# A change to a kernel

A Trainium2 kernel in Tile for eight cores. Each change is traced through the code before it is run; then its result is given, and at the end why.

## The inputs

From the reference program:

~~~python
D_MODEL = 1024
BATCH = 1
SEQ = 1024
DEPTH = 1
N_BRANCH = 4
BW = 256
EPS = 1e-6
RWKV_HEADS = 4
RWKV_HEAD = BW // RWKV_HEADS
RWKV_DECAY_LORA = 64
RWKV_A_LORA = 64
RWKV_SHIFT_WIDTH = 3 * BW + RWKV_DECAY_LORA + RWKV_A_LORA
RWKV_LN_EPS = 64e-5
HGRN_HEADS = 4
HGRN_EXPAND = BW // HGRN_HEADS
HGRN_VHEAD = BW // HGRN_HEADS
HGRN_CHUNK = 64
RET_HEADS = 4
RET_VHEAD = BW // RET_HEADS
RET_QKHEAD = RET_VHEAD // 2
RET_QK = RET_HEADS * RET_QKHEAD
RET_CHUNK = 128
ROPE_BASE = 10000.0
LRU_BLOCKS = 4
LRU_BLOCK = BW // LRU_BLOCKS
CONV_WIDTH = 4
LRU_C = 8.0
IN_SPLITS = (
    BW, BW, BW, RWKV_DECAY_LORA, RWKV_A_LORA, BW,
    BW, BW, BW, BW,
    RET_QK, RET_QK, BW, BW,
    BW, BW,
    N_BRANCH * D_MODEL,
)
IN_WIDTH = sum(IN_SPLITS)
kernel_name = "hybrid_rwkv7_hgrn2_retnet_rglru_trunk"
~~~

The reference program's inputs, by name, type and shape, before any split over the cores:

~~~text
x: bfloat16 [1, 1024, 1024]
c: bfloat16 [1, 1024]
norm_g: bfloat16 [1, 1024]
w_mod: bfloat16 [1, 1024, 3072]
b_mod: bfloat16 [1, 3072]
w_in: bfloat16 [1, 1024, 7552]
rwkv_mu: bfloat16 [1, 896]
rwkv_w0: bfloat16 [1, 256]
rwkv_w2: bfloat16 [1, 64, 256]
rwkv_a0: bfloat16 [1, 256]
rwkv_a2: bfloat16 [1, 64, 256]
rwkv_kk: bfloat16 [1, 256]
rwkv_ka: bfloat16 [1, 256]
rwkv_rk: bfloat16 [1, 256]
rwkv_ln_g: bfloat16 [1, 256]
rwkv_ln_b: bfloat16 [1, 256]
hgrn_lb: bfloat16 [1, 256]
hgrn_norm_g: bfloat16 [1, 256]
ret_norm_g: bfloat16 [1, 256]
lru_conv_w: bfloat16 [1, 4, 256]
lru_conv_b: bfloat16 [1, 256]
lru_wa: bfloat16 [1, 4, 64, 64]
lru_ba: bfloat16 [1, 256]
lru_wx: bfloat16 [1, 4, 64, 64]
lru_bx: bfloat16 [1, 256]
lru_lam: bfloat16 [1, 256]
w_branch: bfloat16 [1, 4, 256, 1024]
w_out: bfloat16 [1, 1024, 1024]
final_g: bfloat16 [1024]
~~~

## The kernel

This version passes the check below. Parts that the changes do not touch are left out, as marked.

~~~python
import ml_dtypes
import numpy as np
import concourse.bass as bass
from concourse import mybir
from concourse.libnrt import PhysicalAddress, get_dma_mask_from_physical, logical_to_physical_core_id
BF = mybir.dt.bfloat16
F32 = mybir.dt.float32
U16 = mybir.dt.uint16
AF = mybir.ActivationFunctionType
OP = mybir.AluOpType
ds = bass.ds
HALO = 4
W = 128 + HALO
LEVELS = (64, 32, 16, 8, 4, 2, 1)
def input_shard_spec():
    return {
        "x": (None, ("core_a", "core_b", "hbm"), None),
        "w_mod": (None, None, ("core_a", "core_b", "hbm")),
        "b_mod": (None, ("core_a", "core_b", "hbm")),
    }
class _Pack:
    def __init__(self):
        self.parts, self.at, self.n = [], {}, 0
    def add(self, name, arr):
        arr = np.asarray(arr, dtype=np.float64).reshape(128, -1)
        self.at[name] = (self.n, self.n + arr.shape[1])
        self.parts.append(arr)
        self.n += arr.shape[1]
    def array(self):
        return np.concatenate(self.parts, axis=1)
def _tables():
# ... lines 32 to 37 left out
    hm = np.zeros((128, 7, 64))
    for li, m in enumerate(LEVELS):
        c = np.arange(64)
        blk = c // m
# ... lines 42 to 85 left out
def kernel(tc, ins, outs):
    nc = tc.nc
    V, A, G, T = nc.vector, nc.scalar, nc.gpsimd, nc.tensor
# ... lines 89 to 96 left out
    with ExitStack() as es:
# ... lines 98 to 100 left out
        def S(shape, dt, name, tag=None):
            return sb.tile(shape, dt, name=name, tag=tag or name)
        def P2(name):
            return ps.tile([128, 512], F32, name=name, tag="mm", bufs=2)
        def PG(name):
            return ps.tile([128, 512], F32, name=name, tag="g", bufs=6)
# ... lines 107 to 122 left out
        win = ins["w_in"][0].rearrange("(k p) n -> p k n", p=128)
        gw = S([128, 4096], BF, "gw")
        ws = []
        off0 = pid_sp + ((pid_sp + 1) // 8) * 4
        off1 = pid_sp + 9 + (pid_sp + 6) // 8 + ((pid_sp + 5) // 8) * 4 + ((pid_sp + 3) // 8) * 4
        off2 = pid_sp + 7 + ((pid_sp + 6) // 8) * 6 + ((pid_sp + 4) // 8) * 4 + ((pid_sp + 2) // 8) * 3
        offs = (off0, off1, off2)
        def load_ws(q):
            w = gw[:, 1024 * q:1024 * q + 1024].rearrange("p (k n) -> p k n", k=8)
            ws.append(w)
            return nc.sync.dma_start(w, win[:, :, ds(nc.sync.snap(offs[q] * 128), 128)])
        load_ws(0)
        PR = S([37, 128], BF, "PR")
        at = {}
        r = 0
        for key, n in (("rwkv_mu", 7), ("rwkv_w0", 2), ("rwkv_a0", 2), ("rwkv_kk", 2), ("rwkv_ka", 2), ("rwkv_rk", 2),
                       ("lru_lam", 2), ("lru_conv_w", 8), ("lru_conv_b", 2), ("lru_ba", 2), ("lru_bx", 2),
                       ("hgrn_norm_g", 2), ("ret_norm_g", 2)):
            src = ins[key][0]
            src = src.flatten().rearrange("(r c) -> r c", c=128)
            nc.sync.dma_start(PR[r:r + n, :], src)
            at[key] = r
            r += n
        lora = S([128, 256], BF, "lora")
        nc.sync.dma_start(lora[0:64, :], ins["rwkv_w2"][0])
        nc.sync.dma_start(lora[64:128, :], ins["rwkv_a2"][0])
        load_ws(1)
        load_ws(2)
        CB = S([128, cb.n], BF, "CB")
        nc.sync.dma_start(CB[:], cb_d[:])
        CU = S([128, cu.n], U16, "CU")
        nc.sync.dma_start(CU[:], cu_d[:])
        def cbs(name):
            a, b = cb.at[name]
            return CB[:, a:b]
        xg = S([128, 2, 8, 4, 128], BF, "xg", tag="gH")
        modr = S([128, 8, 3], F32, "modr")
        dst = [S([128, 8, W], BF, "dst%d" % s) for s in range(3)]
        mgd = S([128, 8, 512], BF, "mgd")
        SRx = S([128, 8, 128], F32, "SRx")
        SR = SRx[:].bitcast(BF)
        SHx = S([128, 8, 102], F32, "SHx")
        SH = SHx[:].bitcast(BF)
        big = S([128, 2, 8, 512], BF, "big")
        cc = es.enter_context(tc.collective(
            replica_groups=[list(range(8))],
            shared_outs=[xg[:], modr[:], dst[0][:], dst[1][:], dst[2][:], mgd[:], SRx[:], SHx[:], big[:]], sems=14))
        def gather(i, o, src):
            inc = cc.remote_dma_broadcast_einops(o[:], src[:], remote_sem=cc.sems[i], repeat="R p f -> S p R f")
            cc.wait_inc(cc.sems[i], 16, acquire=[o[:]])
        def a2a(i, o, src):
            cc.remote_dma_broadcast_einops(o[:], src, remote_sem=cc.sems[i], rearrange="R p S f -> S p R f")
            cc.wait_inc(cc.sems[i], 16, acquire=[o[:]])
        mh = S([128, 8], F32, "mh")
        G.memset(mh[:], -0.5)
        eps6 = S([128, 1], F32, "eps6")
        G.memset(eps6[:], 1e-6)
        eps64 = S([128, 1], F32, "eps64")
        G.memset(eps64[:], 64e-5)
        zeros = S([128, 512], BF, "zeros")
        def zero_ps(t, n):
            T.matmul(t[:, 0:n], lhsT=zeros[:, 0:128], rhs=zeros[:, 0:n], start=True, stop=True, skip_group_check=True)
        def mm(o, l, r_, start=True, stop=True):
            T.matmul(o, lhsT=l, rhs=r_, start=start, stop=stop, skip_group_check=True)
        def keep_warm(t, n, rhs=None):
            for _ in range(n):
                if rhs is None:
                    T.matmul(t[:, 0:512], lhsT=zeros[:, 0:128], rhs=zeros[:, 0:512], start=True, stop=True, skip_group_check=True)
                else:
                    T.matmul(t[:, 0:512], lhsT=ident, rhs=rhs, start=True, stop=True, skip_group_check=True)
        ALL = {mybir.EngineType.PE, mybir.EngineType.DVE, mybir.EngineType.Activation, mybir.EngineType.Pool}
        front = tc.manual_schedule(engines=ALL)
        front.__enter__()
# ... lines 196 to 199 left out
        cth = S([128, 8], F32, "cth")
        A.activation(cth[:], c_sb[:], AF.Tanh, scale=0.5)
        csl = S([128, 8], F32, "csl")
        V.scalar_tensor_tensor(csl[:], cth[:], 1.0, c_sb[:], OP.add, OP.mult)
# ... lines 204 to 206 left out
        scr = [wk.tile([128, 1024], BF, name="scr", tag="scr", bufs=2) for _ in range(2)]
# ... lines 208 to 214 left out
        V.tensor_scalar(dg[:], ident, rs[:], None, OP.mult)
        xl = gw[:, 3072:4096].rearrange("p (a k t) -> p a k t", a=2, k=4)
        modp = P2("modp")
        mods = S([128, 3], F32, "mods")
        sends = []
        def share(i, o, src):
            cc.remote_dma_broadcast_einops(o, src, remote_sem=cc.sems[i], repeat="R p k t -> S p R k t")
            sends.append(cc.last_trigger)
        tps = [PG("xtp") for _ in range(2)]
        for hf in range(2):
            for q in range(4):
                k = 4 * hf + q
                T.matmul(tps[hf][:, 128 * q:128 * q + 128], lhsT=xo[:, 128 * k:128 * k + 128], rhs=dg[:], start=True, stop=True)
        for hf in range(2):
            i_ = tps[hf][:].rearrange("p (q t) -> p q t", q=4)
            A.copy(xl[:, hf, 0:2], i_[:, 0:2])
            V.tensor_copy(xl[:, hf, 2:4], i_[:, 2:4])
        for i in range(3):
            for k in range(8):
                T.matmul(modp[:, i:i + 1], lhsT=wmod[:, k, 128 * i:128 * i + 128], rhs=sc[:, k:k + 1], start=(k == 0), stop=False, skip_group_check=True)
            T.matmul(modp[:, i:i + 1], lhsT=bm[0:1, 128 * i:128 * i + 128], rhs=one1[:], start=False, stop=True, skip_group_check=True)
        V.tensor_copy(mods[:], modp[:, 0:3])
        share(7, xg[:, 0], xl[:, 0])
        cc.remote_dma_broadcast_einops(modr[:], mods[:], remote_sem=cc.sems[0], repeat="R p f -> S p R f")
        share(8, xg[:, 1], xl[:, 1])
        last_send = sends[-1].ins
        cc.wait_inc(cc.sems[0], 16, acquire=[modr[:]])
        cc.wait_inc(cc.sems[7], 16, acquire=[xg[:, 0]])
        cc.wait_inc(cc.sems[8], 16, acquire=[xg[:, 1]])
        lw = S([128, 2, 2, 128], BF, "lw")
        G.memset(lw[:], 0.0)
        G.memset(zeros[:], 0.0)
        SC = S([128, 8, 128], BF, "SC")
# ... lines 248 to 260 left out
        LH = S([128, 2, 9], F32, "LH")
# ... lines 262 to 273 left out
        ngp = ps.tile([128, 1024], BF, name="ngp", tag="mm", bufs=2)
# ... lines 275 to 280 left out
        V.scalar_tensor_tensor(gk[:], md[:, 8:16], 1.0, ngt[:], OP.add, OP.mult)
        def hn(k):
            return xg[:, k // 4, :, k % 4, :]
        def modulate(k):
            if k % 4 == 2:
                A.activation(hn(k), hn(k), AF.Identity, bias=md[:, k:k + 1], scale=gk[:, k:k + 1])
            else:
                V.tensor_scalar(hn(k), hn(k), gk[:, k:k + 1], md[:, k:k + 1], OP.mult, OP.add)
        halves = [[(P2 if q == 0 else PG)("u%d" % q) for _ in range(2)] for q in range(3)]
        def project(q, ks):
            for k in ks:
                for hf in range(2):
                    T.matmul(halves[q][hf][:].rearrange("p (r t) -> p r t", r=4), lhsT=ws[q][:, k, :], rhs=hn(k)[:, 4 * hf:4 * hf + 4, :], start=(k == 0), stop=(k == 7), skip_group_check=True)
        def features(q):
            u = usrc[q]
            for hf in range(2):
                o = u[:, 4 * hf:4 * hf + 4, HALO:W]
                i_ = halves[q][hf][:].rearrange("p (q t) -> p q t", q=4)
                if hf == 0 or q == 2:
                    A.copy(o, i_)
                else:
                    V.tensor_copy(o, i_)
            (G if q == 2 else V).tensor_copy(u[:, 1:8, 0:HALO], u[:, 0:7, 128:W])
            a2a(1 + q, dst[q], u)
            return cc.last_trigger.ins
        def after(send, *dmas):
            for d in dmas:
                tc.add_manual_dep(d.ins, send.name, mybir.DependencyInfo(mybir.DependencyClass.Sync, mybir.DependencyReason.DATA), reason="load behind an exchange")
# ... lines 309 to 315 left out
        sent = features(0)
        wmg = big[:, 1]
        after(sent, nc.sync.dma_start(wmg, win[:, :, ds(nc.sync.snap(pid_sp * 512 + 3456), 512)]))
        prp = ps.tile([128, 1024], BF, name="prp", tag="mm", bufs=2)
        T.transpose(prp[:, 0:37], PR[:], ident[0:37, 0:37])
        PT = S([128, 37], F32, "PT")
        V.tensor_copy(PT[:], prp[:, 0:37])
        def par(key, i=0, n=1):
            return PT[:, at[key] + i:at[key] + i + n]
# ... lines 325 to 330 left out
        HP = S([128, 8], F32, "HP")
        V.tensor_scalar(HP[:, 0:4], PT[:, at["rwkv_w0"]:at["rwkv_w0"] + 4], 0.5, None, OP.mult)
        V.tensor_scalar(HP[:, 4:8], PT[:, at["lru_ba"]:at["lru_ba"] + 4], 0.5, None, OP.mult)
        KA = S([128, 4], F32, "KA")
        V.tensor_scalar(KA[:, 0:2], par("rwkv_ka", 0, 2), 0.5, None, OP.mult)
        V.tensor_scalar(KA[:, 2:4], par("rwkv_ka", 0, 2), -0.5, 1.0, OP.mult, OP.add)
        NG = S([128, 4], F32, "NG")
# ... lines 338 to 344 left out
        PC = S([128, 514], BF, "PC")
        gCs = S([128, 9], F32, "gCs")
        after(sent, nc.sync.dma_start(wl[:, :, 0:256], win[:, :, 1664:1920]),
              nc.sync.dma_start(wl[:, :, 256:512], win[:, :, 2432:2688]),
              nc.sync.dma_start(PC[:], pc_d[ds(pid_sp, 1), :, :].rearrange("o p f -> p (o f)")),
              nc.sync.dma_start(gCs[:], gc_d[ds(pid_sp, 1), :, :].rearrange("o p f -> p (o f)")))
        for gi, key in enumerate(("lru_wa", "lru_wx")):
            wv = ins[key][0].rearrange("(p h) i j -> h i p j", h=2)
            for hf in range(2):
# ... lines 354 to 359 left out
        SUM = SUMx[:].bitcast(BF)
        SUHx = S([128, 102], F32, "SUHx")
        SUH = SUHx[:].bitcast(BF)
        SUHf = SUHx[:, 96:102]
        mxa, mxb = P2("mxa"), P2("mxb")
        def shifted(o, q):
            mm(o, ident, d0[:, q, cur], start=True, stop=False)
            mm(o, mud[:, q, 0, :], d0[:, q, prev], start=False, stop=False)
            mm(o, mud[:, q, 1, :], d0[:, q, cur], start=False, stop=True)
        shifted(mxa[:, 256:384], 6)
        for p in range(2):
# ... lines 371 to 374 left out
        tw = S([128, 128], BF, "tw")
        A.activation(tw[0:64, :], mxa[0:64, 256:384], AF.Tanh)
        V.tensor_copy(tw[64:128, :], mxa[64:128, 256:384])
        ksq = S([128, 256], BF, "ksq")
        for p in range(2):
            A.activation(ksq[:, 128 * p:128 * p + 128], k_[:, p, :], AF.Square, scale=par("rwkv_kk", p))
        knp = PG("knp")
        for p in range(2):
# ... lines 383 to 395 left out
        for p in range(2):
            A.activation(th[:, 0, p, :], zps[0][:, 128 * p:128 * p + 128], AF.Tanh, bias=HP[:, p:p + 1], scale=0.5)
        for p in range(2):
            A.activation(kk0[:, p, :], k_[:, p, :], AF.Identity, scale=par("rwkv_kk", p))
        for p in range(2):
            A.activation(th[:, 1, p, :], zps[1][:, 128 * p:128 * p + 128], AF.Tanh, bias=HP[:, 2 + p:3 + p], scale=0.5)
        rv = S([128, 4, 128], BF, "rv")
        r_, v_ = rv[:, 0:2, :], rv[:, 2:4, :]
        c_dec = -0.5 * float(np.exp(-0.5))
        lwt = wk.tile([128, 256], F32, name="lwt", tag="tf", bufs=8)
# ... lines 406 to 410 left out
        E2 = S([128, 2, 128], F32, "E2")
        A.activation(E2[:], bt[:, :, 1:129], AF.Exp, scale=-1.0)
        A.copy(rv[:].rearrange("p a t -> p (a t)"), mxb[:])
        fr = [d0[:, 7, cur], d1[:, 2, cur]]
        fa = wk.tile([128, 2, 128], F32, name="fa", tag="tf", bufs=8)
        sp = S([128, 8], F32, "sp")
        khg = S([128, 2, 128], BF, "khg")
        for p in range(2):
            A.activation(fa[:, p, :], fr[p], AF.Softplus, scale=-1.0)
        A.activation(sp[:, 0:2], par("lru_lam", 0, 2), AF.Softplus, scale=-1.0)
        rnb = S([128, 4, 64], BF, "rnb")
        V.tensor_copy(rnb[:], rn[:].unsqueeze(2).to_broadcast([128, 4, 64]))
# ... lines 423 to 426 left out
        am = wk.tile([128, 2, 128], F32, name="am", tag="tf", bufs=8)
        V.tensor_scalar(am[:], th[:, 1], -0.5, -0.5, OP.mult, OP.add)
        kk = S([128, 2, 128], BF, "kk")
        V.tensor_tensor(kk[:].rearrange("p a b -> p (a b)"), kkf, rnp[:, 0:256], OP.mult)
        AR = S([128, 2, 2, 128], BF, "AR")
        V.tensor_tensor(AR[:, :, 0, :], kk[:], E3[:, :, 0:128], OP.mult)
        nka = S([128, 2, 128], BF, "nka")
        V.tensor_tensor(nka[:], kk[:], am[:], OP.mult)
        KB = S([128, 2, 2, 128], BF, "KB")
        V.tensor_tensor(KB[:, 0], nka[:], E2[:], OP.mult)
        masks = {}
        def hr(h):
            return slice(64 * (h % 2), 64 * (h % 2) + 64), h // 2
        def byhalf(t, hf):
            return t.rearrange("p (a b) t -> p a b t", b=2)[:, :, hf]
        for n in ("lt", "le", "m1", "m1t"):
            a, b = cu.at[n]
            masks[n] = CU[:, a:b].unsqueeze(1).to_broadcast([128, 2, 128])
        sab = [PG("sab") for _ in range(2)]
        for hf in range(2):
            rows = slice(64 * hf, 64 * hf + 64)
            for p in range(2):
                mm(sab[hf][:, 128 * p:128 * p + 128], KB[rows, 0, p, :], AR[rows, p, 0, :])
            for p in range(2):
                mm(sab[hf][:, 256 + 128 * p:384 + 128 * p], AR[rows, p, 0, :], KB[rows, 0, p, :])
        features_done = features(2)
        hno = S([128, 8, 128], BF, "hno", tag="gM")
        for hf in range(2):
            A.copy(hno[:, 4 * hf:4 * hf + 4, :].unsqueeze(1), xg[:, hf, ds(pid_a, 1), :, :])
        for p in range(2):
            A.activation(khg[:, p, :], fr[p], AF.Tanh, scale=-0.5)
        for w_, n, lo in ((-1, "lt", 0), (0, "m1", 256), (1, "m1t", 0)):
            for hf in range(2):
                V.copy_predicated(byhalf(SC[:, 0:4], hf) if w_ < 0 else DD0[:, :, w_, hf, :], masks[n], sab[hf][:, lo:lo + 256].rearrange("p (a t) -> p a t", a=2))
        mgs = gw[:].rearrange("p (r n) -> p r n", r=8)
        box = {}
        def gate_start(j):
            mp = box["mgp"] = P2("mgp")
            for k in range(8):
                T.matmul(mp[:], lhsT=hn(k)[:, j, :], rhs=wmg[:, k, :], start=(k == 0), stop=(k == 7))
        def gate_end(j):
            A.activation(mgs[:, j, :], box["mgp"][:], AF.Tanh, scale=0.5)
        def merge_gate(j):
            gate_start(j)
            gate_end(j)
        gate_start(0)
        front.__exit__(None, None, None)
        mid = tc.manual_schedule(engines={mybir.EngineType.DVE, mybir.EngineType.Activation, mybir.EngineType.Pool})
        mid.__enter__()
        wb = S([128, 8, 1024], BF, "wb", tag="gX")
        lng = S([128, 256], BF, "lng")
        lnb = S([128, 256], BF, "lnb")
        fg = S([128, 1024], BF, "fg")
        after(features_done, nc.sync.dma_start(lng[:], ins["rwkv_ln_g"][0].partition_broadcast(128)),
              nc.sync.dma_start(lnb[:], ins["rwkv_ln_b"][0].partition_broadcast(128)),
              nc.sync.dma_start(wb[:], ins["w_branch"][0].rearrange("b (p q) n -> q (b p) n", q=128)),
              nc.sync.dma_start(fg[:], ins["final_g"][:].partition_broadcast(128)))
        wo_d = ins["w_out"][0].rearrange("(k p) n -> p k n", p=128)
        woa = usw[:].rearrange("p (k n) -> p k n", k=4)
        after(features_done, nc.sync.dma_start(woa, wo_d[:, 0:4]))
        def off_block(m, eng):
            t = wk.tile([128, 4, 128], BF, name="offb", tag="offb", bufs=3)
            eng.tensor_tensor(t[:], SC[:, 0:4], cbs("inv%d" % m).unsqueeze(1).to_broadcast([128, 4, 128]), OP.mult)
            box[m] = t
        def evac(st, o, i_):
            if st == 0:
                A.copy(o, i_)
            else:
                V.tensor_copy(o, i_)
        def level(m, fill_a=None, fill_b=None):
            off, new = box[m], {}
            with tc.high_priority():
                banks = []
                for st in range(2):
                    Dc, Dt = box["D", st], box["Dt", st]
                    p1, x2 = PG("p1"), PG("x2")
                    for h in range(2):
                        mm(p1[:, 128 * h:128 * h + 128], off[:, 2 * st + h, :], Dc[:, h, :])
                    if st == 0:
                        mm(x2[:], ident, box["DD", st].rearrange("p w h t -> p (w h t)"), start=True, stop=True)
                    banks.append((p1, x2))
                for st in range(2):
                    Dc, Dt = box["D", st], box["Dt", st]
                    p1, x2 = banks[st]
                    P1 = wk.tile([128, 2, 128], BF, name="P1", tag="P1%d" % st, bufs=2)
                    evac(st, P1[:].rearrange("p h t -> p (h t)"), p1[:, 0:256])
                    for h in range(2):
                        if m != 64:
                            mm(x2[:, 128 * h:128 * h + 128], Dt[:, h, :], P1[:, h, :], start=st == 1, stop=True)
                    for h in range(2):
                        mm(x2[:, 256 + 128 * h:384 + 128 * h], P1[:, h, :], Dt[:, h, :], start=st == 1, stop=True)
            if m < 32:
                off_block(4 * m, G)
            if fill_a:
                fill_a()
            with tc.high_priority():
                for st in range(2):
                    new[st] = wk.tile([128, 2, 2, 128], BF, name="DD", tag="DD%d" % st, bufs=2)
# ... lines 525 to 537 left out
        def keep(st, t):
            box["DD", st], box["D", st], box["Dt", st] = t, t[:, 0], t[:, 1]
# ... lines 540 to 553 left out
        tpp = ps.tile([128, 8, 128], BF, name="tpp", tag="g", bufs=6)
# ... lines 555 to 557 left out
        VT = S([128, 256], BF, "VT")
        A.copy(VT[:], tpp[:, 0:2, :].rearrange("p a b -> p (a b)"))
        AAV = S([128, 4, 2, 64], BF, "AAV")
# ... lines 561 to 567 left out
        KE = S([128, 8, 2, 128], BF, "KE")
        yc = S([128, 2, 128], BF, "yc")
        lt = S([128, 2, 2, 128], F32, "lt")
        la = wk.tile([128, 2, 128], F32, name="la", tag="tf", bufs=8)
        ltn = wk.tile([128, 2, 128], F32, name="ltn", tag="tf", bufs=8)
        mult = wk.tile([128, 2, 128], F32, name="mult", tag="tf", bufs=8)
# ... lines 574 to 576 left out
        RS = S([128, 4, 128], BF, "RS")
        VL = S([128, 512], BF, "VL")
# ... lines 579 to 585 left out
        QT = S([128, 2, 128], BF, "QT")
        box["Kt"] = Kt
        SG = S([128, 8, 128], BF, "SG")
        gt = S([128, 8, 128], BF, "gt")
        QE = El
        def score_rb():
            t = [PG("score") for _ in range(2)]
            for hf in range(2):
                rows = slice(64 * hf, 64 * hf + 64)
                for p in range(2):
                    mm(t[hf][:, 128 * p:128 * p + 128], KB[rows, 0, p, :], AR[rows, p, 1, :])
                V.copy_predicated(byhalf(SC[:, 4:8], hf), masks["le"], t[hf][:, 0:256].rearrange("p (a t) -> p a t", a=2))
        ltle = CU[:, cu.at["lt"][0]:cu.at["le"][1]].unsqueeze(1).to_broadcast([128, 2, 256])
        def score_k(hf):
            rows = slice(64 * hf, 64 * hf + 64)
            t = box["sk"] = PG("score")
            for p in range(2):
                mm(t[:, 256 * p:256 * p + 256], KB[rows, 1, p, :], AR[rows, p, :, :].rearrange("k a t -> k (a t)"))
        def score_k_end(hf):
            V.copy_predicated(SCk[:].rearrange("p (a b) s t -> p a b (s t)", b=2)[:, :, hf], ltle, box["sk"][:].rearrange("p (a t) -> p a t", a=2))
        def level_decays():
            for li, m in enumerate(LEVELS):
                bv = b_.rearrange("p a (n w) -> p (a n) w", w=2 * m)
                dv = Dl[:, li].rearrange("p a (n w) -> p (a n) w", w=2 * m)
                ref = bv[:, :, m - 1:m].to_broadcast([128, 128 // m, m])
                G.tensor_tensor(dv[:, :, 0:m], ref, bv[:, :, 0:m], OP.subtract)
                G.tensor_tensor(dv[:, :, m:2 * m], bv[:, :, m:2 * m], ref, OP.subtract)
        def weigh_keys(a, b):
            V.tensor_tensor(KE[:, a:b], El[:, a:b], khg[:].unsqueeze(1).to_broadcast([128, b - a, 2, 128]), OP.mult)
        def weigh_queries(a, b):
            V.tensor_tensor(QE[:, a:b], El[:, a:b], qh.unsqueeze(1).to_broadcast([128, b - a, 2, 128]), OP.mult)
        iyt = wk.tile([128, 2, 128], F32, name="iyt", tag="tf", bufs=8)
        iy = wk.tile([128, 2, 128], F32, name="iy", tag="tf", bufs=8)
        def f2a():
            score_k(0)
        def f2b():
# ... lines 622 to 629 left out
            for p in range(2):
                for j in range(4):
                    T.matmul(xcp[:, 128 * p:128 * p + 128], lhsT=cwd[:, 2 * j + p, :], rhs=d1[:, 5 + p, HALO - 3 + j:HALO - 3 + j + 128], start=(j == 0), stop=(j == 3))
            vlp = box["vlp"] = P2("vlp")
            for k in range(8):
                T.matmul(vlp[:], lhsT=hno[:, k, :], rhs=wl[:, k, :], start=(k == 0), stop=(k == 7))
        def f4b():
# ... lines 637 to 646 left out
            for gi in range(2):
                for p in range(2):
                    q = 2 * gi + p
                    mm(lgp[:, 128 * q:128 * q + 128], lw[:, gi, p, :], yc[:, p, :])
            gate_start(1)
        def lru_gate(gi):
            for p in range(2):
                q = 2 * gi + p
                A.activation(lt[:, gi, p, :], box["lgp"][:, 128 * q:128 * q + 128], AF.Tanh, bias=HP[:, 4 + q:5 + q], scale=0.5)
        def f8a():
            A.copy(AAV[:, :, 1, :], box["avp"][:, 0:256].rearrange("p (h d) -> p h d", h=4))
            rc = wk.tile([128, 2, 128], F32, name="rc", tag="tf", bufs=8)
            G.tensor_tensor(rc[:], d1[:, 3:5, cur], PC[:, 0:256].rearrange("p (a b) -> p a b", a=2), OP.mult)
            box["rc"] = rc
            level_decays()
        def f8b():
            lru_gate(0)
            lru_gate(1)
            for p in range(2):
                V.scalar_tensor_tensor(rk[:, p, :], r_[:, p, :], par("rwkv_rk", p), kp[:, p, :], OP.mult, OP.mult)
            gate_end(1)
            tpq = box["tpq"] = ps.tile([128, 8, 128], BF, name="tpq", tag="g", bufs=6)
            for p in range(2):
# ... lines 670 to 672 left out
            mm(rp[:, 0:256], cbs("rot"), d1[:, 3:5, cur])
            gate_start(2)
        def f16b():
            A.activation(Elf[:, 1792:2304], Dlf[:, 1792:2304], AF.Exp)
            A.activation(ltn[:, 0, :], lt[:, 0, 0, :], AF.Tanh, bias=sp[:, 4:5], scale=sp[:, 4:5])
            A.activation(ltn[:, 1, :], lt[:, 0, 1, :], AF.Tanh, bias=sp[:, 5:6], scale=sp[:, 5:6])
            V.tensor_copy(BKt[:].rearrange("p a h d -> p (a h d)"), box["tpq"][:, 0:4, :].rearrange("p a b -> p (a b)"))
            rsn = wk.tile([128, 2, 128], F32, name="rsn", tag="tf", bufs=8)
# ... lines 681 to 685 left out
            G.tensor_tensor(Qbd[:], rq[:, 0, :].unsqueeze(1).to_broadcast([128, 4, 128]), cbs("hd4").unsqueeze(2).to_broadcast([128, 4, 128]), OP.mult)
            gate_end(2)
            bnp = box["bnp"] = PG("bnp")
            for p in range(2):
                mm(bnp[:, 2 * p:2 * p + 2], rk[:, p, :], cbs("ind2"))
            htp = box["htp"] = ps.tile([128, 8, 128], BF, name="htp", tag="g", bufs=6)
            for p in range(2):
                T.transpose(htp[:, p, :], KE[:, 7, p, :], ident)
            T.transpose(htp[:, 2, :], rq[:, 1, :], ident)
            gate_start(3)
            A.activation(Elf[:, 0:1024], Dlf[:, 0:1024], AF.Exp)
            weigh_keys(0, 4)
        def f32a():
            for p in range(2):
                A.activation(la[:, p, :], lt[:, 0, p, :], AF.Exp, bias=sp[:, 6 + p:7 + p], scale=sp[:, 6 + p:7 + p])
            weigh_queries(0, 4)
        def f32b():
            lden = wk.tile([128, 2, 128], F32, name="lden", tag="tf", bufs=8)
            V.tensor_tensor(lden[:], la[:], la[:], OP.mult)
            V.scalar_tensor_tensor(mult[:], lden[:], 1.0, ltn[:], OP.add, OP.mult)
            bon = wk.tile([128, 4, 64], F32, name="bon", tag="tf", bufs=8)
            V.tensor_tensor(bon[:], VT[:].rearrange("p (h d) -> p h d", h=4), box["bnp"][:, 0:4].unsqueeze(2).to_broadcast([128, 4, 64]), OP.mult)
            V.tensor_tensor(bnf[:], bon[:].rearrange("p h d -> p (h d)"), lnb[:], OP.add)
            A.copy(Kt[:], box["htp"][:, 0:3, :].rearrange("p a b -> p (a b)"))
            gate_end(3)
            dqp = box["dqp"] = PG("dqp")
            for p in range(2):
                mm(dqp[:, 2 * p:2 * p + 2], qkp[:, p, :], cbs("ind2"))
            rsc = box["rsc"] = PG("rsc")
            mm(rsc[:], rq[:, 1, :], Qbd[:].rearrange("p a b -> p (a b)"))
            gate_start(4)
            for q in range(2, 6):
                G.tensor_scalar(SG[:, q, :], d2[:, q, cur], NG[:, q - 2:q - 1], None, OP.mult)
            A.activation(Elf[:, 1024:1792], Dlf[:, 1024:1792], AF.Exp)
            weigh_keys(4, 7)
            G.tensor_tensor(iyt[:], lt[:, 1], yc[:], OP.mult)
            G.tensor_tensor(iy[:], iyt[:], yc[:], OP.add)
        def f64a():
            weigh_queries(4, 7)
            V.tensor_tensor(QE[:, 8], El[:, 8], qh, OP.mult)
        gate_end(0)
        level(2, f2a, f2b)
        level(4, None, f4b)
        level(8, f8a, f8b)
        level(16, None, f16b)
        level(32, f32a, f32b)
        level(64, f64a)
        mid.__exit__(None, None, None)
        mid = tc.manual_schedule(engines=ALL)
        mid.__enter__()
        WU = S([128, 4, 2, 64], BF, "WU")
        WUf = WU[:].rearrange("p h a d -> p (h a d)")
        lu = wk.tile([128, 2, 128], F32, name="lu", tag="tf", bufs=8)
        wup = [PG("wup") for _ in range(2)]
        def gates():
            for j in range(5, 8):
                mp = P2("mgp")
                for k in range(8):
                    T.matmul(mp[:], lhsT=hn(k)[:, j, :], rhs=wmg[:, k, :], start=(k == 0), stop=(k == 7))
                    if k < 7:
                        yield
                A.activation(mgs[:, j, :], mp[:], AF.Tanh, scale=0.5)
                yield
        for h in range(4):
            mm(wup[h // 2][:, 128 * (h % 2):128 * (h % 2) + 128], box["Dt", h // 2][:, h % 2, :], AAV[:, h].rearrange("p a d -> p (a d)"))
        A.copy(WUf[:, 0:256], wup[0][:, 0:256])
        V.tensor_copy(WUf[:, 256:512], wup[1][:, 0:256])
        gates = gates()
        def fill(n):
            for _ in range(n):
                next(gates, None)
        fill(2)
        gp = PG("gp")
        zero_ps(gp, 256)
        for h in range(4):
            rows, p = hr(h)
            mm(gp[rows, 64 * p:64 * p + 64], BKt[:, 1, h, :], VT[:, 64 * h:64 * h + 64], start=False)
        hg = PG("hg")
        for h in range(4):
            p, hf = h // 2, h % 2
            mm(hg[64 * hf:64 * hf + 64, 64 * p:64 * p + 64], box["Kt"][:, 64 * h:64 * h + 64], VL[:, 64 * h:64 * h + 64])
        for h in range(4):
            rows, p = hr(h)
            mm(gp[rows, 64 * p:64 * p + 64], BKt[:, 0, h, :], WU[:, h, 1, :], start=False)
            mm(gp[rows, 128 + 64 * p:192 + 64 * p], WU[:, h, 0, :], BKt[:, 0, h, :], start=False)
        for h in range(4):
            mm(hg[32 * h:32 * h + 32, 128:192], box["Kt"][:, 256 + 32 * h:256 + 32 * h + 32], VL[:, 256 + 64 * h:256 + 64 * h + 64])
        A.activation(mult[:], mult[:], AF.Sqrt)
        gate_end(4)
        V.tensor_copy(SUM[:, 128:256], gp[:, 0:128])
        for p in range(2):
            V.scalar_tensor_tensor(SUM[:, 64 * p:64 * p + 64], cbs("id64"), E3[:, p, 128:129], gp[:, 128 + 64 * p:192 + 64 * p], OP.mult, OP.add)
        V.tensor_tensor(dV[:], VL[:, 0:256].rearrange("p (h d) -> p h d", h=4), box["dqp"][:, 0:4].unsqueeze(2).to_broadcast([128, 4, 64]), OP.mult)
        V.tensor_tensor(RS[:], box["rsc"][:].rearrange("p (a b) -> p a b", a=4), cbs("causal").unsqueeze(1).to_broadcast([128, 4, 128]), OP.mult)
        for p in range(2):
            V.tensor_tensor_scan(lA[:, p, :], la[:, p, :], zf[:], 1.0, OP.mult, OP.add)
        gather(5, SRx, SUMx)
        V.tensor_scalar(mult[:, :, 0:1], mult[:, :, 0:1], PC[:, 512:513], None, OP.max)
        V.scalar_tensor_tensor(lu[:], iy[:], 0.5, mult[:], OP.mult, OP.mult)
        V.tensor_copy(SUH[:, 0:128], hg[:, 0:128])
        V.tensor_scalar(SUH[:, 128:192], hg[:, 128:192], gCs[:, 0:1], None, OP.mult)
        for p in range(2):
            V.tensor_tensor_scan(lh[:, p, :], la[:, p, :], lu[:, p, :], 0.0, OP.mult, OP.add)
        V.tensor_copy(SUHf[:, 2:4], lA[:, :, 127])
# ... lines 790 to 810 left out
        gtb = wk.tile([128, 8, 128], BF, name="gtb", tag="scr", bufs=2)
# ... lines 812 to 814 left out
        def local_scores(h):
            p, hf = h // 2, h % 2
            rows = slice(64 * hf, 64 * hf + 64)
            sps = PG("sps")
            for li, m in enumerate(LEVELS):
                qv = QE[rows, li, p, :].rearrange("k (n s w) -> k n s w", s=2, w=m)[:, :, 1, :]
                mm(sps[:, 64 * li:64 * li + 64], KE[rows, li, p, :], qv)
            spss.append(sps)
        def local_mask(h):
            V.tensor_tensor(Pm[:, h, :], spss[h][:, 0:448], cbs("hmask"), OP.mult)
        def local_values(h):
            p, hf = h // 2, h % 2
            rows = slice(64 * hf, 64 * hf + 64)
            for li, m in enumerate(LEVELS):
                ov = op[rows, 128 * p:128 * p + 128].rearrange("v (n s w) -> v n s w", s=2, w=m)[:, :, 1, :]
                mm(ov, VL[:, 64 * h:64 * h + 64], Pm[:, h, 64 * li:64 * li + 64], start=False)
# ... lines 831 to 842 left out
        for p in range(2):
            V.tensor_tensor_scan(LH[:, p, 1:9], SRf[:, :, 2 + p], SRf[:, :, 4 + p], 0.0, OP.mult, OP.add)
        gpieces = [lambda q=q: A.activation(gt[:, q:q + 2, :], d2[:, q:q + 2, cur], AF.Tanh, scale=0.5) for q in (2, 4, 0)]
        gpieces.append(lambda: A.activation(gt[:, 6, :], d1[:, 7, cur], AF.Tanh, scale=0.5))
        gpieces.append(lambda: A.activation(gt[:, 7, :], d2[:, 6, cur], AF.Tanh, scale=0.5))
        between = {2: lambda: local_scores(3), 3: lambda: local_values(0), 4: lambda: local_values(1), 5: lambda: local_values(2), 6: lambda: local_values(3)}
        for c in range(1, 7):
            cp = PG("cp")
            mm(cp[:, 0:128], ident, SR[:, c, 128:256], start=True, stop=True)
            for p in range(2):
                mm(cp[:, 64 * p:64 * p + 64], MTbd[:, c, p, :], Sst[:, c, p, :], start=False, stop=True)
            A.copy(Sst[:, c + 1].rearrange("k p d -> k (p d)"), cp[:, 0:128])
            if gpieces:
# ... lines 856 to 866 left out
                V.scalar_tensor_tensor(HRst[:, c + 1, q, :], HRst[:, c, q, :], SRf[:, c, q:q + 1], SH[:, c, 64 * q:64 * q + 64], OP.mult, OP.add)
        RW = S([128, 8, 64], F32, "RW", tag="gE")
        G.tensor_tensor(RW[:], SH[:, :, 128:192], gCs[:, 1:9].unsqueeze(2).to_broadcast([128, 8, 64]), OP.mult)
        G.tensor_tensor(RW[:, 0:4], RW[:, 0:4], RW[:, 4:8], OP.add)
        G.tensor_tensor(RW[:, 0:2], RW[:, 0:2], RW[:, 2:4], OP.add)
        for h in range(4):
            rows = slice(32 * h, 32 * h + 32)
            G.tensor_tensor(Rbd[rows, h, :], RW[rows, 0, :], RW[rows, 1, :], OP.add)
        for hf in range(2):
            rows = slice(64 * hf, 64 * hf + 64)
            A.copy(Sbd[rows].rearrange("k p (a d) -> k p a d", a=2)[:, :, hf, :], Sst[rows, ds(pid_a, 1), :, :].rearrange("k o p d -> k (o p) d"))
        hin = S([128, 2, 1], F32, "hin")
        A.copy(hin[:], LH[:, :, ds(pid_a, 1)])
        gbc = S([128, 1024], BF, "gbc")
        for hf in range(2):
            gbp = PG("gbp")
            for q in range(4):
                mm(gbp[:, 128 * q:128 * q + 128], gtb[:, 4 * hf + q, :], ident)
            A.copy(gbc[:, 512 * hf:512 * hf + 512], gbp[:])
        for hf in range(2):
            rows = slice(64 * hf, 64 * hf + 64)
            A.copy(Hbd[rows].rearrange("k p (a d) -> k p a d", a=2)[:, :, hf, :], HRst[rows, ds(pid_a, 1), 0:2, :].rearrange("k o p d -> k (o p) d"))
        for p in range(2):
            mm(yp[:, 128 * p:128 * p + 128], QT[:, p, :], Sbd[:, p, :], start=False)
        for p in range(2):
            mm(op[:, 256 + 128 * p:256 + 128 * p + 128], Rbd[:, 2 * p:2 * p + 2, :].rearrange("k h d -> k (h d)"), rq[:, 0, :], start=False)
        fill(24)
        for pp in range(2):
            mm(op[:, 128 * pp:128 * pp + 128], Hbd[:, pp, :], QE[:, 8, pp, :], start=False)
        osq = S([128, 512], BF, "osq")
        A.activation(osq[:], op[:], AF.Square)
        gs = wk.tile([128, 4, 128], BF, name="gs", tag="offb", bufs=3)
        G.tensor_tensor(gs[:], gt[:, 2:6], SG[:, 2:6], OP.mult)
        G.tensor_tensor(SG[:, 2:6], SG[:, 2:6], gs[:], OP.add)
        a2a(4, mgd, mgs)
        wob = S([128, 4, 1024], BF, "wob", tag="gH")
        after(cc.last_trigger.ins, nc.sync.dma_start(wob[:], wo_d[:, 4:8]))
        wo = [woa[:, k] for k in range(4)] + [wob[:, k] for k in range(4)]
        mgf = mgd[:].rearrange("p r n -> p (r n)")
        V.scalar_tensor_tensor(SG[:, 6], gt[:, 6], 1.0, d1[:, 7, cur], OP.add, OP.mult)
        V.scalar_tensor_tensor(SG[:, 7], gt[:, 7], 1.0, d2[:, 6, cur], OP.add, OP.mult)
        V.scalar_tensor_tensor(SG[:, 0:2], gt[:, 0:2], 1.0, d2[:, 0:2, cur], OP.add, OP.mult)
        YT = S([128, 8, 128], BF, "YT")
        hss = []
        for p in range(2):
            hs = wk.tile([128, 128], F32, name="hs", tag="hs", bufs=2)
            V.scalar_tensor_tensor(hs[:], lA[:, p, :], hin[:, p, :], lh[:, p, :], OP.mult, OP.add)
            hss.append(hs)
        for p in range(2):
            V.scalar_tensor_tensor(YT[:, 6 + p, :], hss[p][:], 0.5, SG[:, 6 + p, :], OP.mult, OP.mult)
        zs, gbs = {}, {}
        def rows_of(b, pool):
            zs[b] = []
            for hf in range(2):
                z = pool("z")
                for p in range(2):
                    T.matmul(z[:], lhsT=YT[:, 2 * b + p, :], rhs=wb[:, 2 * b + p, 512 * hf:512 * hf + 512], start=(p == 0), stop=(p == 1))
                zs[b].append(z)
        rows_of(3, P2)
        omp = PG("omp")
        orn = S([128, 8], F32, "orn")
        for q in range(4):
            mm(omp[:, 2 * q:2 * q + 2], osq[:, 128 * q:128 * q + 128], cbs("ind2"))
        A.activation(orn[:], omp[:, 0:8], AF.Sqrt, bias=eps6[:], scale=1.0 / 64)
        st = S([128, 4, 6], F32, "st")
        mv = S([128, 4, 2], F32, "mv")
        rsd = S([128, 4], F32, "rsd")
        nbs = S([128, 4], F32, "nbs")
        yn = S([128, 256], BF, "yn")
        for h in range(4):
            V.bn_stats(st[:, h, :], yp[:, 64 * h:64 * h + 64])
        for h in range(4):
            V.bn_aggr(mv[:, h, :], st[:, h, :])
# ... lines 940 to 943 left out
        for t in mtps:
            keep_warm(t, 1)
            zero_ps(t, 512)
        onb = S([128, 8, 64], BF, "onb")
        onp = PG("onp")
        ytp = ps.tile([128, 8, 128], BF, name="ytp", tag="g", bufs=6)
        def heads_a():
            V.reciprocal(orn[:], orn[:])
            V.tensor_copy(onb[:], orn[:].unsqueeze(2).to_broadcast([128, 8, 64]))
            for q in range(4):
                mm(onp[:, 128 * q:128 * q + 128], onb[:, 2 * q:2 * q + 2, :].rearrange("p h d -> p (h d)"), ident)
            V.reciprocal(rsd[:], rsd[:])
            V.scalar_tensor_tensor(nbs[:], mv[:, :, 0], -1.0, rsd[:], OP.mult, OP.mult)
            for h in range(4):
                A.activation(yn[:, 64 * h:64 * h + 64], yp[:, 64 * h:64 * h + 64], AF.Identity, bias=nbs[:, h:h + 1], scale=rsd[:, h:h + 1])
        def heads_b():
            for q in range(2):
                V.tensor_tensor(YT[:, 2 + 2 * q:4 + 2 * q, :].rearrange("p a b -> p (a b)"), onp[:, 256 * q:256 * q + 256], onS[:, 256 * q:256 * q + 256], OP.mult)
        def heads_n():
            V.tensor_tensor(yn[:], yn[:], lng[:], OP.mult)
            V.tensor_tensor(yn[:], yn[:], bnf[:], OP.add)
        def heads_t():
            for p in range(2):
                T.transpose(ytp[:, p, :], yn[:, 128 * p:128 * p + 128], ident)
        def heads_c():
            V.scalar_tensor_tensor(YT[:, 0:2, :], ytp[:, 0:2, :], 0.5, SG[:, 0:2, :], OP.mult, OP.mult)
        def gated(b, halves=(0, 1)):
            if b not in gbs:
                if b == 2:
                    gbs[b] = [wk.tile([128, 512], BF, name="gh", tag="offb", bufs=3)[:] for _ in range(2)]
                else:
                    gb = wk.tile([128, 1024], BF, name="gb", tag="scr", bufs=2)
                    gbs[b] = [gb[:, 0:512], gb[:, 512:1024]]
            for hf in halves:
                V.scalar_tensor_tensor(gbs[b][hf], mgf[:, 1024 * b + 512 * hf:1024 * b + 512 * hf + 512], 1.0, zs[b][hf][:], OP.add, OP.mult)
        def mt_warm(n):
            for i in range(n):
                mm(mtps[i % 2][:], zeros[:, 0:128], zeros[:], start=False)
        def gather_up(b):
            for hf in range(2):
                for n in range(4):
                    mm(mtps[hf][:, 128 * n:128 * n + 128], gbs[b][hf][:, 128 * n:128 * n + 128], ident, start=False)
        mt_warm(2)
        heads_a()
        heads_b()
        mt_warm(2)
        gated(3, (0,))
        heads_n()
        gated(3, (1,))
        rows_of(1, PG)
        heads_t()
        rows_of(2, P2)
        gated(1, (0,))
        heads_c()
        gated(1, (1,))
        gather_up(3)
        rows_of(0, PG)
        gated(2)
        gather_up(1)
        gated(0)
        gather_up(2)
        gather_up(0)
        MT = S([128, 8, 128], BF, "MT", tag="gM")
        for hf in range(2):
            A.activation(MT[:, 4 * hf:4 * hf + 4, :].rearrange("p a b -> p (a b)"), mtps[hf][:], AF.Copy, scale=0.5)
        hh = S([128, 1024], F32, "hh", tag="gA")
        fss = S([128, 3], F32, "fss")
        scr = wk.tile([128, 1024], BF, name="scr", tag="scr", bufs=2)
        blocks = (slice(0, 512), slice(512, 896), slice(896, 1024))
        for i, cols in enumerate(blocks):
            n = cols.stop - cols.start
            z = P2("oz")
            for k in range(8):
                T.matmul(z[:, 0:n], lhsT=MT[:, k, :], rhs=wo[k][:, cols], start=(k == 0), stop=(k == 7))
            V.tensor_tensor(hh[:, cols], z[:, 0:n], gbc[:, cols], OP.mult)
            V.tensor_tensor(hh[:, cols], hh[:, cols], xo[:, cols], OP.add)
            A.activation(scr[:, cols], hh[:, cols], AF.Square, scale=1.0 / 32, accum_out=fss[:, i:i + 1])
            if i == 0:
                G.tensor_tensor(hh[:, cols], hh[:, cols], fg[:, cols], OP.mult)
# ... lines 1023 to 1028 left out
        obs = [S([128, 512], BF, "ob%d" % hf) for hf in range(2)]
        A.activation(obs[0][:], hh[:, 0:512], AF.Copy, scale=frs[:])
        V.tensor_scalar(obs[1][:], hh[:, 512:1024], frs[:], None, OP.mult)
        mid.__exit__(None, None, None)
        land = big[:].rearrange("p a r n -> p (a r n)").rearrange("p (h r n) -> p h r n", h=2, r=8)
        def engines(src, dst_):
            return get_dma_mask_from_physical(src % 128, dst_ % 128)
        def cores(arm):
            base = arm.logical - arm.logical % 8
            return [logical_to_physical_core_id(base + r, arm.node_id_4) for r in range(8)]
        of = out[0].rearrange("(r p) (h n) -> p h r n", p=128, h=2)
        for hf in (1, 0):
            (nc.sync if hf else nc.scalar).dma_start(of[:, hf, 0, :], obs[hf][:])
        for arm in tc.SwitchCoreId([mybir.EngineType.Pool]):
            node, rank = cores(arm), arm.logical % 8
            root = PhysicalAddress.from_phys(node[0], node_id=arm.node_id_4)
            if rank:
                for hf in (1, 0):
                    cc.remote_dma(land[:, hf, rank, :], obs[hf][:], remote_sem=cc.sems[10 + 2 * (rank // 4) + hf], pid=root.pnc, routing_id=root.rid, dma_engine_mask=engines(node[rank], node[0]))
        for lo, hi in ((1, 4), (4, 8)):
            for hf in (1, 0):
                for arm in tc.SwitchCoreId([mybir.EngineType.Pool]):
                    node, rank = cores(arm), arm.logical % 8
                    if rank == 0:
                        cc.wait_inc(cc.sems[10 + 2 * (lo // 4) + hf], sum(engines(n, node[0]).bit_count() for n in node[lo:hi]), acquire=[land[:, hf, lo:hi, :]])
                (nc.sync if hf else nc.scalar).dma_start(of[:, hf, lo:hi], land[:, hf, lo:hi])
~~~

## The check

Each version is built for the chip and then run in the instruction-level simulator with its race detector on. The run must end, and the outputs must be finite and agree with the reference within bounds. A version can fail by a data race, a semaphore race, a deadlock, NaN or inf, wrong values, a read of memory that it has not written, or a refusal by the build. The simulator fills memory that was never written with NaN and refuses most reads of bytes that still belong to an earlier tile. Tile gives a tile its slot at its first write; tiles of one tag take their slots in the order in which the code first writes them, while other ready work may be reordered; a deadlock over slots is found when the kernel is built. The race detector takes semaphore waits and drains, with what follows from them, as order. Queue order serves between TensorE's matmuls and transposes, except in the row-tile case below; on another engine it does not order a compute instruction's write after an earlier compute instruction's read, whatever the distance. It also counts as data races, when nothing orders them, two engines on one PSUM bank and 32-partition quadrant, reads included; two matmuls from different row tiles of one tiling mode into one bank and quadrant; and two Pool instructions in which different Q7 cores both read or both write the same 16 partitions, the cores being counted from each operand's start partition. A wait on an engine's compute instruction covers its earlier compute instructions. Most reads of SBUF or PSUM bytes last written under another tensor's name are refused, padding included.

## Change 1, to the kernel above

~~~diff
--- before.py
+++ after.py
@@ -158,7 +158,7 @@
         xg = S([128, 2, 8, 4, 128], BF, "xg", tag="gH")
         modr = S([128, 8, 3], F32, "modr")
         dst = [S([128, 8, W], BF, "dst%d" % s) for s in range(3)]
-        mgd = S([128, 8, 512], BF, "mgd")
+        mgd = S([128, 2, 8, 256], BF, "mgd")
         SRx = S([128, 8, 128], F32, "SRx")
         SR = SRx[:].bitcast(BF)
         SHx = S([128, 8, 102], F32, "SHx")
@@ -458,14 +458,23 @@
         for w_, n, lo in ((-1, "lt", 0), (0, "m1", 256), (1, "m1t", 0)):
             for hf in range(2):
                 V.copy_predicated(byhalf(SC[:, 0:4], hf) if w_ < 0 else DD0[:, :, w_, hf, :], masks[n], sab[hf][:, lo:lo + 256].rearrange("p (a t) -> p a t", a=2))
-        mgs = gw[:].rearrange("p (r n) -> p r n", r=8)
+        mgs = gw[:].rearrange("p (a r n) -> p a r n", a=2, r=8)
         box = {}
-        def gate_start(j):
-            mp = box["mgp"] = P2("mgp")
-            for k in range(8):
-                T.matmul(mp[:], lhsT=hn(k)[:, j, :], rhs=wmg[:, k, :], start=(k == 0), stop=(k == 7))
-        def gate_end(j):
-            A.activation(mgs[:, j, :], box["mgp"][:], AF.Tanh, scale=0.5)
+        def gate_steps(g):
+            mp = box["mgp", g] = P2("mgp")
+            for q in range(2):
+                for k in range(8):
+                    T.matmul(mp[:, 256 * q:256 * q + 256], lhsT=hn(k)[:, (2 * g + q) % 8, :], rhs=wmg[:, k, 256 * (g // 4):256 * (g // 4) + 256], start=(k == 0), stop=(k == 7), skip_group_check=True)
+                    yield
+        def gate_start(g):
+            for _ in gate_steps(g):
+                pass
+        def gate_end(g):
+            j = 2 * g % 8
+            A.activation(mgs[:, g // 4, j:j + 2, :], box["mgp", g][:].rearrange("p (r n) -> p r n", r=2), AF.Tanh, scale=0.5)
+        def gate_send(half):
+            cc.remote_dma_broadcast_einops(mgd[:, half], mgs[:, half], remote_sem=cc.sems[(6, 4)[half]], rearrange="R p S f -> S p R f")
+            cc.wait_inc(cc.sems[(6, 4)[half]], 16, acquire=[mgd[:, half]])
         def merge_gate(j):
             gate_start(j)
             gate_end(j)
@@ -720,6 +729,7 @@
             weigh_keys(4, 7)
             G.tensor_tensor(iyt[:], lt[:, 1], yc[:], OP.mult)
             G.tensor_tensor(iy[:], iyt[:], yc[:], OP.add)
+            gate_send(0)
         def f64a():
             weigh_queries(4, 7)
             V.tensor_tensor(QE[:, 8], El[:, 8], qh, OP.mult)
@@ -738,21 +748,18 @@
         lu = wk.tile([128, 2, 128], F32, name="lu", tag="tf", bufs=8)
         wup = [PG("wup") for _ in range(2)]
         def gates():
-            for j in range(5, 8):
-                mp = P2("mgp")
-                for k in range(8):
-                    T.matmul(mp[:], lhsT=hn(k)[:, j, :], rhs=wmg[:, k, :], start=(k == 0), stop=(k == 7))
-                    if k < 7:
-                        yield
-                A.activation(mgs[:, j, :], mp[:], AF.Tanh, scale=0.5)
-                yield
+            for g in range(5, 8):
+                for n, _ in enumerate(gate_steps(g)):
+                    if n == 15:
+                        gate_end(g)
+                    yield
         for h in range(4):
             mm(wup[h // 2][:, 128 * (h % 2):128 * (h % 2) + 128], box["Dt", h // 2][:, h % 2, :], AAV[:, h].rearrange("p a d -> p (a d)"))
         A.copy(WUf[:, 0:256], wup[0][:, 0:256])
         V.tensor_copy(WUf[:, 256:512], wup[1][:, 0:256])
         gates = gates()
         def fill(n):
-            for _ in range(n):
+            for _ in range(2 * n):
                 next(gates, None)
         fill(2)
         gp = PG("gp")
@@ -898,11 +905,10 @@
         gs = wk.tile([128, 4, 128], BF, name="gs", tag="offb", bufs=3)
         G.tensor_tensor(gs[:], gt[:, 2:6], SG[:, 2:6], OP.mult)
         G.tensor_tensor(SG[:, 2:6], SG[:, 2:6], gs[:], OP.add)
-        a2a(4, mgd, mgs)
+        gate_send(1)
         wob = S([128, 4, 1024], BF, "wob", tag="gH")
         after(cc.last_trigger.ins, nc.sync.dma_start(wob[:], wo_d[:, 4:8]))
         wo = [woa[:, k] for k in range(4)] + [wob[:, k] for k in range(4)]
-        mgf = mgd[:].rearrange("p r n -> p (r n)")
         V.scalar_tensor_tensor(SG[:, 6], gt[:, 6], 1.0, d1[:, 7, cur], OP.add, OP.mult)
         V.scalar_tensor_tensor(SG[:, 7], gt[:, 7], 1.0, d2[:, 6, cur], OP.add, OP.mult)
         V.scalar_tensor_tensor(SG[:, 0:2], gt[:, 0:2], 1.0, d2[:, 0:2, cur], OP.add, OP.mult)
@@ -975,7 +981,7 @@
                     gb = wk.tile([128, 1024], BF, name="gb", tag="scr", bufs=2)
                     gbs[b] = [gb[:, 0:512], gb[:, 512:1024]]
             for hf in halves:
-                V.scalar_tensor_tensor(gbs[b][hf], mgf[:, 1024 * b + 512 * hf:1024 * b + 512 * hf + 512], 1.0, zs[b][hf][:], OP.add, OP.mult)
+                V.scalar_tensor_tensor(gbs[b][hf].rearrange("p (a n) -> p a n", a=2), mgd[:, :, 2 * b + hf, :], 1.0, zs[b][hf][:].rearrange("p (a n) -> p a n", a=2), OP.add, OP.mult)
         def mt_warm(n):
             for i in range(n):
                 mm(mtps[i % 2][:], zeros[:, 0:128], zeros[:], start=False)
~~~

### Trace

1. The hunks in order.
 - mgd goes from [128, 8, 512] to [128, 2, 8, 256], still 8192 B per partition.
 - mgs becomes the view (a=2, r=8, n=256) of gw. The gate functions split into `gate_steps`, `gate_start`, `gate_end` and `gate_send`, using tag "mm", hn, wmg and semaphores 6 and 4.
 - f32b ends with `gate_send(0)`.
 - `gates` runs g = 5..7 in sixteen steps each, and `fill` doubles its count.
 - `a2a(4, mgd, mgs)` becomes `gate_send(1)`, and `mgf` goes.
 - `gated` reads `mgd[:, :, 2 * b + hf, :]`.

2. Do the new groups compute the same gates? `(2 * g + q) % 8` with weight columns `256 * (g // 4)` gives:
 - g=0: token blocks 0 and 1, columns 0..255.
 - g=3: blocks 6 and 7, columns 0..255.
 - g=4: 8 % 8 = 0 and 1, columns 256..511.
 - g=7: blocks 6 and 7, columns 256..511.
 All sixteen pairs occur once. `gate_end` has j = 0, 2, 4, 6 in each half and writes `mgs[:, g // 4, j:j + 2, :]`. The input bank viewed as r=2, n=256 has q outermost, as the matmuls wrote it. Values and shapes agree.

3. Does the second accumulation group in the bank damage the first? Columns 0..255 finish all eight k before q=1 issues its `start=(k == 0)`. On the Trainium skill's PSUM page, first_mm clears written-bits over the whole 2 KiB bank and quadrants, but not the data. The q=0 group has no matmul left to add, and q=1's later matmuls find the bits on 256..511 set by its own first one. Between steps the filler matmuls go to other tiles, which hold other banks. All outputs span 128 partitions with full 128-row operands, so no row tiles differ. The two sums are intact.

4. Do the step counts agree? The old generator yielded after k=0..6 and once after the Tanh: 8 per group, 24 in all. The new one does sixteen matmuls. At n = 15 the last matmul has been emitted, then `gate_end(g)` runs, then the yield, so there are 16 per group and 48 in all. `fill(2)` takes 4 steps; `fill(24)` takes 48, which finishes any remainder. Old next number 8 emitted the last matmul and the Tanh; new next number 16 does the same. First writes and releases of "mm" slots therefore stay at the same code positions: group 5 begins in fill(2) while group 4 holds the other slot, and `gate_end(4)` comes later, as before. The key `box["mgp", g]` names the right tile: `gate_end(4)` reads group 4 although group 5 has been created. No new slot wait arises.

5. Is half 0 complete at `gate_send(0)`? Groups run as follows: `gate_start(0)` in front and `gate_end(0)` before level(2); start 1 in f4b, end 1 in f8b; start 2 in f8b, end 2 in f16b; start 3 in f16b, end 3 in f32b. Then f32b starts group 4 and, at its end, sends. Ends 0..3 wrote elements 0..2047 of gw, all of half 0. Tile sees the send read those bytes, so the DMA waits for the ACT writes. `gate_end(4)` onward writes 2048..4095, disjoint from the source still being read.

6. Does an early Tanh overwrite live gw data? `gate_end(0)` writes elements 0..511, which held ws[0]; the old version wrote the same elements. Group 4 writes 2048..2559, ws[2], after `features(2)` has consumed its projection. Groups 6 and 7 write 3072..4095, the xl source, whose broadcasts were awaited in the front section. Tile tracks gw accesses, so each overwrite has its dependency.

7. Are the exchange layouts right? `mgs[:, half]` is [p, S=8, 256] and `mgd[:, half]` is [p, R=8, 256], fitting "R p S f -> S p R f". Both are contiguous 2048-element slices; `xg[:, 0]` is already passed in that form. The shared-out list holds `mgd[:]` whole. Each wait acquires exactly the half its sends land in, so no byte is read before arrival: `gated` reads both halves, and both waits precede it.

8. Can Pool hang on the new early wait? Each core's half-0 send needs only its own `gate_end(3)` and earlier exchanges. After f32b the Pool work is independent of peers until gather(5), which comes after this wait on every core. In `level`, `off_block(4 * m, G)` is guarded by m < 32, so the last one has been issued before this fill. No core's half-0 send waits on anything a peer issues after its own half-0 wait, so there is no cycle.

9. Are semaphores 4 and 6 exclusive? Printed users are 0 (modr), 1..3 (features), 4 (now only half 1), 5 (SRx), 7 and 8 (xg) and 10..13 (landing), out of `sems=14`. Index 6 has no printed user, and neither has 9. The gather into SHx lies in left-out lines and must take an index. If that were 6, a fast core's SHx increment could satisfy a peer's half-0 wait, because receipt on one core does not prove receipt on another. The deciding line is left out; nothing printed uses 6 twice, and 14 indices leave room for both exchanges. This stays the open risk.

10. Is `gated` right and legal? The old column 1024b + 512hf + n is sender R = 2b+hf, column n. The new view [128, 2, 256] gives sender 2b+hf with columns 256a+n, and the output and z are split the same way. For b=3, hf=1 it reads sender 7. One tensor input is in PSUM and the output is bf16 in SBUF, legal for VectorE. `gbs` keeps its flat 512-column APs, so `gather_up` is unchanged.

11. Does the removed `mgf` leave a user? The only printed use was in `gated`. `merge_gate` still calls existing names. `cc.last_trigger.ins` after `gate_send(1)` is the half-1 trigger, and wob's overwrite of xg still waits for the gate matmuls through slot release.

12. Weighing: layout, accumulation bits, step counts, slot order and waits all close. The riskiest new access is the half-0 remote write into `mgd[:, 0]` while the kernel goes on; `cc.wait_inc(cc.sems[(6, 4)[half]], 16, acquire=[mgd[:, half]])` closes it, provided semaphore 6 is otherwise unused. Should that fail, a semaphore race would be met first. The forecast is a pass.

Verdict before the run: it passes the check (chance of passing: 77 in 100).

### Result

The version passed the check.

## Why change 1 passed

A near version read memory that it had not written, or went out of bounds:

~~~text
concourse.bass_interp.WorkerFailure: Worker process crashed during simulation: 1 (exit code 1), 2 (exit code 1), 3 (exit code 1), 4 (exit code 1), 5 (exit code 1), 6 (exit code 1), 7 (exit code 1), 8 (exit code 1)
Worker 1 raised RuntimeError: Attempt to read data for psum tensor mgp_969 (id: 67) accessed memory that's potentially conflicting with
- mgp_844 (line 104, id: 53)
(The other workers' errors are in this exception's `raised`, and on stderr.)
~~~

From that version to this one:

~~~diff
--- before.py
+++ after.py
@@ -462,5 +462,5 @@
         box = {}
         def gate_steps(g):
-            mp = box["mgp"] = P2("mgp")
+            mp = box["mgp", g] = P2("mgp")
             for q in range(2):
                 for k in range(8):
@@ -472,5 +472,5 @@
         def gate_end(g):
             j = 2 * g % 8
-            A.activation(mgs[:, g // 4, j:j + 2, :], box["mgp"][:].rearrange("p (r n) -> p r n", r=2), AF.Tanh, scale=0.5)
+            A.activation(mgs[:, g // 4, j:j + 2, :], box["mgp", g][:].rearrange("p (r n) -> p r n", r=2), AF.Tanh, scale=0.5)
         def gate_send(half):
             cc.remote_dma_broadcast_einops(mgd[:, half], mgs[:, half], remote_sem=cc.sems[(6, 4)[half]], rearrange="R p S f -> S p R f")
~~~

The place most likely to break is `gate_end(4)`. `f32b` starts group 4. `fill(2)` then takes 4 steps of the generator, which creates group 5's tile and issues its matmuls k=0..3 into columns 0..255. Only after that does `gate_end(4)` run.

With `mp = box["mgp", g] = P2("mgp")` each group keeps its own entry, so `box["mgp", g][:]` with g=4 is the finished tile. The two slots of tag "mm" hold groups 4 and 5 together.

The near version differs only in that key. There `gate_steps(5)` rebinds `box["mgp"]`, so `gate_end(4)` reads group 5's tile, whose columns 256..511 nothing has written yet. The message says a read of `mgp_969` touches memory potentially conflicting with `mgp_844`. It names no groups; likely these are group 5's tile and an earlier gate tile of the same slot.

The old code was safe because its generator kept a local `mp` and left `box["mgp"]` alone. The deciding rule comes from the code (Python rebinding). The refusal of bytes belonging to an earlier tile comes from the check and the message.

On a chip. No chip run of this version is shown, and a pass in the simulator leaves that open.

The trace in hindsight. Step 4 decided it: `box["mgp", g]` gives `gate_end(4)` group 4's tile although group 5 exists, and its counts (16 per group, 48 in all) recount correctly.

Step 6 is false in "whose broadcasts were awaited in the front section": those `wait_inc` calls count arrivals into `xg` on this core, not reads of its own `xl`; Tile's tracking of the send's source read has to guard the overwrite.

Step 8 treats `wait_inc` as a "new early wait" that Pool could hang on. By default it executes nothing and holds no engine; later accesses to `mgd[:, half]` wait.

Step 9 rested on a left-out line for the `SHx` exchange; the pass settles that no race on index 6 was detected.

To carry over. When a generator reuses a helper that stores its tile in a shared dictionary, check whether it runs between another group's start and end, and whether the key still names the tile meant by the later read.
